# A change to a kernel

A Trainium2 kernel in raw Bass. Each change is traced through the code before it is run; then its result is given, and at the end why.

## The inputs

From the reference program:

~~~python
D_MODEL = 1024
BATCH = 1
SEQ = 256
DEPTH = 1
DEC_BATCH = 8
DEC_SEQ = 4
PAST_LEN = 2048
PAGE_SIZE = 128
A_HEADS = 8
A_HEAD_DIM = 64
A_WIDTH = A_HEADS * A_HEAD_DIM
DILATED = ((128, 1), (512, 4), (2048, 16))
WIN_MAX = max(w for w, _ in DILATED)
QB = 128
POOL_WINDOWS = (2, 4, 8, 16)
POOL_GROUPS = len(POOL_WINDOWS)
B_WIDTH = D_MODEL - A_WIDTH
POOL_GROUP_DIM = B_WIDTH // POOL_GROUPS
POOL_STATE = max(POOL_WINDOWS) - 1
MIX_IN = 3 * A_WIDTH + B_WIDTH
MIX_OUT = A_WIDTH + B_WIDTH
N_MEM = 256
X_HEADS = 4
X_HEAD_DIM = D_MODEL // X_HEADS
X_WIDTH = X_HEADS * X_HEAD_DIM
N_EXPERTS = 32
TOP_K = 4
D_FF = D_MODEL
SWIGLU_LIMIT = 7.0
SWIGLU_ALPHA = 1.702
MOE_BLOCK = 128
N_BUCKETS = 32
REL_MAX_DIST = WIN_MAX
RMS_EPS = 1e-6
NEG = -1e30
kernel_name = 'hybrid_dilated_pool_moe_decode_step'
_drawn_inputs = setup_inputs
def setup_inputs(seed: int = 0) -> dict:
    key = jax.random.key(seed)
    ks = iter(jax.random.split(key, 32))
    def nrm(shape, scale=1.0):
        return jax.random.normal(next(ks), shape, jnp.float32) * scale
    def gain(shape):
        return 1.0 + nrm(shape, 0.05)
    lb = min(WIN_MAX, PAST_LEN)
    return {
        'x_prompt': nrm((BATCH, SEQ, D_MODEL)),
        'x_sample': nrm((DEC_BATCH, DEC_SEQ, D_MODEL)),
        'cache_k_win': nrm((DEPTH, DEC_BATCH, lb, A_HEADS, A_HEAD_DIM)),
        'cache_v_win': nrm((DEPTH, DEC_BATCH, lb, A_HEADS, A_HEAD_DIM)),
        'state_pool': nrm((DEPTH, DEC_BATCH, POOL_STATE, B_WIDTH)),
        'cache_mem_k': nrm((DEPTH, DEC_BATCH, N_MEM, X_HEADS, X_HEAD_DIM)),
        'cache_mem_v': nrm((DEPTH, DEC_BATCH, N_MEM, X_HEADS, X_HEAD_DIM)),
        'mem_prompt': nrm((BATCH, N_MEM, D_MODEL)),
        'rel_bias': nrm((N_BUCKETS, A_HEADS), 0.5),
        'g_mix': gain((DEPTH, D_MODEL)),
        'w_in': nrm((DEPTH, D_MODEL, MIX_IN), D_MODEL ** -0.5),
        'w_pool': nrm((DEPTH, POOL_GROUPS, POOL_GROUP_DIM, POOL_GROUP_DIM), POOL_GROUP_DIM ** -0.5),
        'pool_scale': gain((DEPTH, B_WIDTH)),
        'w_out': nrm((DEPTH, MIX_OUT, D_MODEL), MIX_OUT ** -0.5),
        'g_mem': gain((DEPTH, D_MODEL)),
        'g_x': gain((DEPTH, D_MODEL)),
        'w_xq': nrm((DEPTH, D_MODEL, X_WIDTH), D_MODEL ** -0.5),
        'w_xk': nrm((DEPTH, D_MODEL, X_WIDTH), D_MODEL ** -0.5),
        'w_xv': nrm((DEPTH, D_MODEL, X_WIDTH), D_MODEL ** -0.5),
        'w_xo': nrm((DEPTH, X_WIDTH, D_MODEL), X_WIDTH ** -0.5),
        'g_ff': gain((DEPTH, D_MODEL)),
        'w_router': nrm((DEPTH, D_MODEL, N_EXPERTS), D_MODEL ** -0.5),
        'b_router': nrm((DEPTH, N_EXPERTS), 0.01),
        'w_gate_up': nrm((DEPTH, N_EXPERTS, D_MODEL, 2 * D_FF), D_MODEL ** -0.5),
        'b_gate_up': nrm((DEPTH, N_EXPERTS, 2 * D_FF), 0.01),
        'w_down': nrm((DEPTH, N_EXPERTS, D_FF, D_MODEL), D_FF ** -0.5),
        'b_down': nrm((DEPTH, N_EXPERTS, D_MODEL), 0.01),
        'g_final': gain((D_MODEL,)),
    }
def setup_inputs(seed=0):
    import zlib
    import numpy as np
    out = dict(_drawn_inputs(seed))
    spreads = {}
    factors = {'g_x': 3.142, 'b_gate_up': 8.0, 'b_down': 8.0}
    for name, (base, spread) in spreads.items():
        noise = np.random.default_rng([zlib.crc32(name.encode()), seed]).standard_normal(out[name].shape)
        drawn = base * np.exp(spread * noise) if base else spread * noise
        out[name] = __import__('jax').numpy.asarray(drawn.astype(out[name].dtype))
    for name, factor in factors.items():
        out[name] = (out[name] * factor).astype(out[name].dtype)
    return out
~~~

## The kernel

This version passes the check below. Parts that the changes do not touch are left out, as marked.

~~~python
import math
from contextlib import ExitStack
import concourse.bass as bass
import numpy as np
from concourse import mybir
P = 128
D = 1024
KC = D // P
SEQ, DEC_B, DEC_T = 256, 8, 4
NS = DEC_B * DEC_T
T = SEQ + NS
TOK = [(0, P), (P, P), (SEQ, NS)]
PAST = 2048
HEADS, HD = 8, 64
AW = HEADS * HD
NMEM, XH, XHD = 256, 4, 256
POOLW = (2, 4, 8, 16)
STATE = max(POOLW) - 1
# ... lines 19 to 25 left out
NEG = -1e30
EPS = 1e-6
BUCKETS = 32
TOEP = 384
# ... lines 30 to 41 left out
def constants():
# ... lines 43 to 45 left out
    toep = bias_rows(dist, np.where(ok, np.log(np.maximum(count, 1)), NEG))
# ... lines 47 to 79 left out
def build(nc, i, o):
# ... lines 81 to 84 left out
    with ctx:
        def sb(name, shape, dt=f32):
            return ctx.enter_context(nc.sbuf_tensor(name, shape, dt))
        def sem(name):
            return ctx.enter_context(nc.semaphore(name))
# ... lines 90 to 93 left out
        hn = sb("hn", [P, 3, D])
# ... lines 95 to 97 left out
        mv = sb("mv", [P, 2, D])
        att = sb("att", [P, 10112])
        scr = sb("scr", [P, 2048])
        ident = sb("ident", [P, P])
        iota = sb("iota", [P, 2 * CAP])
        ones = sb("ones", [P, P])
# ... lines 104 to 106 left out
        eps = sb("eps", [P, 1])
# ... lines 108 to 111 left out
        slimf = slim[:, :, :].rearrange("p k n -> p (k n)")
# ... lines 113 to 122 left out
        qkvn = att[:, 0:4608].rearrange("p (c t n) -> p c t n", c=3, n=AW)
        qT = att[:, 4608:5760].rearrange("p (c n) -> p c n", n=T)
        kT = att[:, 5760:6912].rearrange("p (c n) -> p c n", n=T)
        UP = STATE + SEQ
        uP = att[:, 6912:6912 + 4 * UP].rearrange("p (g n) -> p g n", n=UP)
        bias = att[:, 8000:10048].rearrange("p (h n) -> p h n", n=SEQ)
        mvf = mv[:, :, :].rearrange("p t n -> p (t n)")
        dT = mvf[:, 0:1152].rearrange("p (g n) -> p g n", n=T)
        US = STATE + DEC_T
        uS = mvf[:, 1152:1152 + 4 * DEC_B * US].rearrange("p (g b n) -> p g b n", b=DEC_B, n=US)
        unew = mvf[:, 1760:1888].rearrange("p (g n) -> p g n", n=NS)
# ... lines 134 to 139 stand in the diff
        wpool = scr[:, 1536:2048].rearrange("p (g n) -> p g n", n=P)
        sum_p = [scr[:, 0:UP], scr[:, UP:2 * UP]]
        sum_s = [scr[:, 600 + 152 * s:600 + 152 * s + 152].rearrange("p (b n) -> p b n", n=US) for s in range(2)]
        lg = [scr[:, 512 * s:512 * s + 512].rearrange("p (h n) -> p h n", n=NMEM) for s in range(2)]
        pT = [scr[:, 1024 + 512 * s:1536 + 512 * s].rearrange("p (c n) -> p c n", n=P) for s in range(2)]
        toep_sb = att[0:HEADS, 8000:8000 + TOEP]
        anti = hn[:, 2, 788:788 + P]
        S_ = [small[:, 128 * s:128 * s + 96].rearrange("p (k t h) -> p k t h", k=3, t=DEC_T) for s in range(2)]
        bs = att[:, 10048:10048 + 64]
        bsw = sb("bsw", [P, 3, DEC_T, HEADS])
        bfr = sb("bfr", [NS, DEC_B, DEC_T, HEADS])
# ... lines 151 to 159 left out
        stat = small[:, 384:440]
# ... lines 161 to 204 left out
        rest = scr[:, D:2 * D]
        MROWS = [P, P, 3 * NS]
        TURN = 7
        bank = [ctx.enter_context(nc.psum_tensor(f"bank{b}", [P, 512], f32)) for b in range(8)]
        sx_bank = bank[7]
        jobs = []
        def add(*name):
            jobs.append(name)
# ... lines 213 to 223 stand in the diff
        for c in range(3):
            add("qkv", 1, c)
        for t in range(DEC_T):
            add("qb", 0, t)
# ... lines 228 to 270 left out
        for kind, n in CROSS:
# ... lines 272 to 295 left out
        def take(pe, *name):
            b, use = place(name)
            if use:
                pe.wait_ge(bank_free[b], use)
            return bank[b], bank_full[b]
        def product(eng, *name):
            b, use = place(name)
            eng.wait_ge(bank_full[b], use + 1)
            return bank[b], bank_free[b]
# ... lines 305 to 307 left out
        loaded = {}
        def load(eng, name, out, in_):
            eng.dma_start(out, in_).then_inc(loaded[name], 16)
        for n in ("x0", "x1", "x2", "rel", "cbias", "cfresh", "cfirst", "ident", "before", "iota", "gcol", "wr",
                  "state", "wpool", "pscale", "toep", "mem", "expert", "diag", "xdiag", "braw0", "braw1", "braw2", "brow", "bdn",
                  "gfin", "anti"):
            loaded[n] = sem(f"loaded_{n}")
# ... lines 315 to 326 left out
        toep_out = sem("toep_out")
        consts = sem("consts")
        cleared = sem("cleared")
# ... lines 330 to 335 stand in the diff
        scaled = sem("scaled")
        scored = sem("scored")
        gmax = sem("gmax")
# ... lines 339 to 357 left out
        stored = {n: sem(f"stored_{n}") for n in ("copies", "kv", "pool", "mk", "mv", "y")}
        dve_done = sem("dve_done")
        act_done = sem("act_done")
# ... lines 361 to 377 left out
        for b in range(DEC_B):
            for src, dst in (("cache_k_win", "k_win_sample"), ("cache_v_win", "v_win_sample")):
                for h in range(2):
                    pieces.append(tuple(ap.rearrange("s h d -> (s h d)").rearrange("(c j a n) -> c a j n", c=2, a=16, j=8)[h]
                                        for ap in (o[dst][0, b, 0:KEEP], i[src][0, b, DEC_T:PAST])))
# ... lines 383 to 385 left out
        SLIM = ["w_xk", "w_xv", "w_out", "w_xq", "w_xo"]
        LEAVES = [0, 4, 1, 5, 2, 6, 3, 7]
        SLIM_LAST = [("mk", 1, 1), ("mv", 1, 1), ("out", 2), ("xq", 7), None]
# ... lines 389 to 403 stand in the diff
            load(sp, "wpool", wpool, i["w_pool"][0].rearrange("g c e -> c g e"))
            load(sp, "pscale", pscale[:, :], i["pool_scale_col"])
            load(sp, "iota", iota[:, :], i["c_iota"])
# ... lines 407 to 423 left out
                for r in range(3):
                    sp.dma_start(dst[r:P:4, 4:8, :], far[r]).then_inc(s, 16)
            sp.wait_ge(cleared, 1)
# ... lines 427 to 432 stand in the diff
            copy(COPIES.pop(0))
            sp.wait_ge(toep_out, 16)
            skew = bass.AP(toep_dram.tensor, 0, [[1, P], [TOEP, HEADS], [1, SEQ]])
            load(sp, "toep", bias, skew)
# ... lines 437 to 495 left out
            sp.wait_ge(stored["mv"], 16)
# ... lines 497 to 536 left out
        def _(pool):
            step = [0]
            def link(ins):
                step[0] += 1
                ins.then_inc(pool_done, 1)
                pool.wait_ge(pool_done, step[0])
            nc.gpsimd.memset(ones[:, :], 1.0).then_inc(consts, 1)
            nc.gpsimd.memset(kfirst[:, 4:8, :], 0.0).then_inc(cleared, 1)
            pool.dma_start(o["pool_sample"][0, :, 0:STATE - DEC_T, :], i["state_pool"][0, :, DEC_T:STATE, :]).then_inc(stored["pool"], 16)
# ... lines 546 to 551 left out
            pool.dma_start(o["pool_prompt"][0, 0], pool_rows[0:STATE, 0:512]).then_inc(stored["pool"], 16)
            read_out(pool, "uts")
            pool.dma_start(o["pool_sample"][0, :, STATE - DEC_T:STATE, :], pool_rows[:, 512:1024]).then_inc(stored["pool"], 16)
            for b in range(DEC_B):
                pool.wait_ge(scored, b + 1)
                nc.gpsimd.partition_all_reduce(gm, mx, P, bass.bass_isa.ReduceOp.max).then_inc(gmax, 1)
                if b == 0:
                    for c, (kp, ks) in ((1, ("k_win_prompt", "k_win_sample")), (2, ("v_win_prompt", "v_win_sample"))):
                        read_out(pool, "qkv", 0, c), read_out(pool, "qkv", 1, c), read_out(pool, "qkv", 2)
                        pool.dma_start(o[kp][0, 0].rearrange("(t p) h d -> p t (h d)", p=P), qkvn[:, c, 0:2, :]).then_inc(stored["kv"], 16)
                        pool.dma_start(o[ks][0, :, KEEP:PAST].rearrange("b t h d -> b t (h d)"),
                                       qkvn[0:NS, c, 2, :]).then_inc(stored["kv"], 16)
                pool.wait_ge(zpart, b + 1)
                nc.gpsimd.partition_all_reduce(zz, zs, P, bass.bass_isa.ReduceOp.add).then_inc(zall, 1)
                if b in (3, 4):
                    if b == 3:
# ... lines 568 to 570 left out
                        pool.dma_start(o["mem_k_prompt"][0, 0].rearrange("(p t) h d -> p t (h d)", p=P),
                                       hn[:, 0:2, :]).then_inc(stored["mk"], 16)
# ... lines 573 to 575 left out
            pool.dma_start(o["mem_v_prompt"][0, 0].rearrange("(p t) h d -> p t (h d)", p=P), mv[:, :, :]).then_inc(stored["mv"], 16)
            for s in range(3):
                pool.wait_ge(loaded[f"braw{s}"], 16)
# ... lines 579 to 582 left out
            for s in (1, 2):
                link(nc.gpsimd.tensor_copy(parts[32 * s:32 * s + 32, :], braw[32 * s:32 * s + 32, :]))
            link(nc.gpsimd.tensor_tensor(braw[64:96, :], braw[64:96, :], parts[64:96, :], ALU.subtract))
            nc.gpsimd.tensor_copy(parts[64:96, :], braw[64:96, :]).then_inc(parts_in, 1)
# ... lines 587 to 593 stand in the diff
            link(nc.gpsimd.tensor_tensor(rest, rest, hparts[0][:, 1, :], ALU.subtract))
            link(nc.gpsimd.tensor_copy(hparts[0][:, 2, :], rest))
            pool.wait_ge(tall, 1)
            pool.wait_ge(stored["mv"], 16)
            link(nc.gpsimd.tensor_copy(hparts2, hn[0:96, 2, :]))
            for s in (1, 2):
                r = slice(NS * s, NS * s + NS)
                link(nc.gpsimd.tensor_tensor(hn[r, 2, :], hn[r, 2, :], hparts2[r, :], ALU.subtract))
                link(nc.gpsimd.tensor_copy(hparts2[r, :], hn[r, 2, :]))
# ... lines 603 to 609 stand in the diff
                c = slice(512 * h, 512 * h + 512)
                link(nc.gpsimd.tensor_copy(hparts[1][:, 0, c], hn[:, 1, c]))
                link(nc.gpsimd.tensor_tensor(rest[:, c], hn[:, 1, c], hparts[1][:, 0, c], ALU.subtract))
                link(nc.gpsimd.tensor_copy(hparts[1][:, 1, c], rest[:, c]))
# ... lines 614 to 619 left out
            pool.wait_ge(stored["mv"], 16)
        @block.scalar
        def _(act):
            A = nc.scalar.activation
            step = [0]
            def link(ins):
                step[0] += 1
                ins.then_inc(act_done, 1)
                act.wait_ge(act_done, step[0])
            def root(col, n, src, junk, wait_eps=False):
# ... lines 630 to 650 stand in the diff
                for s in range(4):
                    ins = A(win[32 * s:32 * s + 32, 8, :], win[96:128, s, :], ACT.Copy)
                ins.then_inc(done, 1)
            def late_keys(b):
# ... lines 655 to 659 left out
            def turned_in(t):
                t0, n = TOK[t]
                for name, dst in (("trq", qT), ("trk", kT)):
                    ps, s = product(act, name, t)
                    A(dst[:, :, t0:t0 + n], ps[:, :].rearrange("p (c n) -> p c n", n=P)[:, :, 0:n], ACT.Copy).then_inc(s, 1)
# ... lines 665 to 669 left out
            for c in range(3):
                ins = A(qkvn[0:NS, c, 2, :], ps[NS * c:NS * c + NS, :], ACT.Copy, scale=HD ** -0.5 if c == 0 else 1.0)
            ins.then_inc(s, 1)
            ps, s = product(act, "utp")
            A(pool_rows[0:STATE, 0:512], ps[0:STATE, :], ACT.Copy).then_inc(s, 1)
            ps, s = product(act, "uts")
            A(pool_rows[:, 512:1024], ps[0:NS, :], ACT.Copy).then_inc(s, 1)
            turned_in(2), turned_in(0)
            act.wait_ge(loaded["pscale"], 16)
# ... lines 679 to 687 stand in the diff
                nk = P * (UNITS[u][1] + 1)
                act.wait_ge(summed, 2 * u + 2)
                for h in range(2):
                    A(lg[u % 2][:, h, 0:nk], lg[u % 2][:, h, 0:nk], ACT.Exp, bias=stat[:, 8 + 4 * (u % 2) + h:9 + 4 * (u % 2) + h],
                      accum_out=stat[:, 10 + 4 * (u % 2) + h:11 + 4 * (u % 2) + h]).then_inc(expd, 1)
            def unit_pt(u):
                w = 2 * P * (UNITS[u][1] + 1)
                ps, s = product(act, "pt", u)
                A(pT[u % 2].rearrange("p c n -> p (c n)")[:, 0:w], ps[:, 0:w], ACT.Copy).then_inc(s, 1)
            def unit_out(u):
                hp, qt = UNITS[u]
                ps, s = product(act, "o", u)
                A(tb[:, hp, P * qt:P * qt + P], ps[:, 0:P], ACT.Copy).then_inc(s, 1)
            def fill(name):
                kind, t, h = name
                ps, s = product(act, *name)
                if kind == "trm":
                    for c in range(4):
                        ins = A(ta[:, 4 * h + c, P * t:P * t + P], ps[:, P * c:P * c + P], ACT.Copy,
# ... lines 707 to 717 stand in the diff
            def sample_out(b):
                ps, s = product(act, "pvt", b)
                c0 = SEQ + DEC_T * b
# ... lines 721 to 726 stand in the diff
            for b in range(1, DEC_B):
                unit_pt(b - 1)
                if b >= 2:
                    sample_out(b - 2)
# ... lines 731 to 753 left out
            def keys_in(b):
                for m in range(2):
                    ps, s = product(act, "trck", b, m, 0)
                    A(ktm[b % 2][:, 0:4, P * m:P * m + P], ps[:, :].rearrange("p (c n) -> p c n", n=P), ACT.Copy).then_inc(s, 1)
            act.wait_ge(stored["kv"], 64)
            keys_in(0), keys_in(1)
            for c in range(8):
                ps, s = product(act, "xq", c)
                A(tb[:, c, :], ps[:, 0:T], ACT.Copy, scale=XHD ** -0.5).then_inc(s, 1)
            def prompt_exp(u):
                act.wait_ge(summed, 17 + u)
                ps, _ = product(act, "xs", u)
                A(lg[u % 2][:, 0, :], ps[:, 0:256], ACT.Exp, bias=stat[:, 8 + 4 * (u % 2):9 + 4 * (u % 2)],
                  accum_out=stat[:, 10 + 4 * (u % 2):11 + 4 * (u % 2)]).then_inc(expd, 1)
                b_, _ = place(("xs", u))
                A(lg[u % 2][:, 1, :], ps[:, 256:512], ACT.Exp, bias=stat[:, 9 + 4 * (u % 2):10 + 4 * (u % 2)],
                  accum_out=stat[:, 11 + 4 * (u % 2):12 + 4 * (u % 2)]).then_inc(bank_free[b_], 1)
            def prompt_pt(u):
                ps, s = product(act, "xpt", u)
                A(pT[u % 2].rearrange("p c n -> p (c n)"), ps[:, :], ACT.Copy).then_inc(s, 1)
            def prompt_out(u):
                hp, qt = XUNITS[u]
                ps, s = product(act, "xo_", u)
                A(ta[:, 4 * hp:4 * hp + 4, P * qt:P * qt + P], ps[:, :].rearrange("p (c n) -> p c n", n=P), ACT.Copy).then_inc(s, 1)
            for kind, n in CROSS:
# ... lines 779 to 783 left out
                elif kind == "xpt":
                    if n == 2:
                        act.wait_ge(xmax_in, 1)
                        A(px, sx_bank[:, 0:NMEM], ACT.Exp, bias=stat[:, 40:41], accum_out=stat[:, 41:42]).then_inc(xexp, 1)
# ... lines 788 to 797 left out
            for g in range(2):
                ps, s = product(act, "pvxt", g)
                A(ta[:, :, SEQ + 16 * g:SEQ + 16 * g + 16], ps[:, 0:128].rearrange("p (c n) -> p c n", n=16), ACT.Copy).then_inc(s, 1)
            for t in ROUTED:
                n = TOK[t][1]
                for part in ([("xo", t, 0), ("xo", t, 1)] if t < 2 else [("xo", 2)]):
# ... lines 804 to 810 stand in the diff
            act.wait_ge(toph, 1)
            for t, (t0, n) in enumerate(TOK):
                A(gate[0:n, t, :], top[0:n, t, 0:4], ACT.Exp, bias=stat[0:n, 20 + t:21 + t], accum_out=stat[0:n, 24 + t:25 + t]).then_inc(gexp, 1)
            act.wait_ge(gt_full, 1)
            A(gT, bank_b[0:EXPERTS, 0:T], ACT.Copy).then_inc(gt_in, 1)
            act.wait_ge(most_in, 1)
            crowd = act.value_load(most[0:1, 0:1], min_val=0, max_val=T)
            act.sem_inc(y_read, 1)
            def step_(n, i, pair):
                act.wait_ge(gc_in, n + 1)
                A(sg, gc, ACT.Sigmoid, scale=1.702).then_inc(sg_in, 1)
                if i % 2:
                    act.wait_ge(back_full, pair + 1)
                    A(back[i // 2], bank_b[:, 0:T], ACT.Copy).then_inc(back_in, 1)
                act.wait_ge(at_full, n + 1)
                A(aT.rearrange("p j h n -> p (j h n)"), bank_t[:, :], ACT.Copy).then_inc(at_in, 1)
# ... lines 827 to 844 left out
        def _(dve):
            V = nc.vector
            step = [0]
            def link(ins):
                step[0] += 1
                ins.then_inc(dve_done, 1)
                dve.wait_ge(dve_done, step[0])
            def inverse_root(col, n, count):
                dve.wait_ge(squares, count)
                r, v, w = stat[0:n, col:col + 1], meansq[0:n, col:col + 1], meansq[0:n, 40:41]
                V.tensor_scalar(v, v, 1.0 / D, EPS, ALU.mult, ALU.add)
                link(V.reciprocal(r, r))
                link(V.tensor_tensor(w, r, r, ALU.mult))
                link(V.tensor_tensor(w, w, v, ALU.mult))
                link(V.tensor_scalar(w, w, -0.5, 1.5, ALU.mult, ALU.add))
                link(V.tensor_tensor(r, r, w, ALU.mult))
            def norm(col, n, src, dst, count):
                inverse_root(col, n, count)
                V.tensor_scalar(dst, src, stat[0:n, col:col + 1], None, ALU.mult).then_inc(normed, 1)
            def norm_turned(t, n, count):
                norm(16 + t, n, x[0:n, t, :].rearrange("n (p k) -> n k p", k=KC), hn[0:n, t, :].rearrange("n (k p) -> n k p", p=P), count)
            def gained(name, dst, col, tiles=(0, 1, 2)):
                for t in tiles:
                    t0, n = TOK[t]
                    for h in range(2):
                        ps, s = product(dve, name, t, h)
                        V.tensor_tensor(dst[:, 4 * h:4 * h + 4, t0:t0 + n], ps[:, :].rearrange("p (c n) -> p c n", n=P)[:, :, 0:n],
                                        col[:, 4 * h:4 * h + 4].unsqueeze(2).broadcast_to([P, 4, n]), ALU.mult).then_inc(s, 1)
            V.memset(eps[:, :], EPS).then_inc(consts, 1)
# ... lines 874 to 891 stand in the diff
            read_out(dve, "state")
            for g, w in enumerate(POOLW):
                sp_, ss_ = uP[:, g, :], uS[:, g]
                m, turn = 1, 0
                while m < w:
                    dp, dss = sum_p[turn], sum_s[turn]
                    V.tensor_tensor(dp[:, 2 * m - 1:UP], sp_[:, 2 * m - 1:UP], sp_[:, m - 1:UP - m], ALU.add)
                    link(V.tensor_tensor(dss[:, :, 2 * m - 1:US], ss_[:, :, 2 * m - 1:US], ss_[:, :, m - 1:US - m], ALU.add))
# ... lines 900 to 907 left out
                dve.sem_inc(pooled, 1)
# ... lines 909 to 918 left out
            def logits(u):
# ... lines 920 to 924 left out
                for h in range(2):
                    ps, s = product(dve, "s", u, h)
                    V.tensor_tensor(lg[u % 2][:, h, 0:nk], ps[:, 0:nk], bias[:, 2 * hp + h, SEQ - nk:SEQ], ALU.add).then_inc(s, 1)
                for h in range(2):
                    read_out(dve, "s", u, h)
                    c = 8 + 4 * (u % 2) + h
                    V.tensor_reduce(stat[:, c:c + 1], lg[u % 2][:, h, 0:nk], AX.X, ALU.max, negate=True).then_inc(summed, 1)
            def share(u, n, nk):
                c = 10 + 4 * (u % 2)
                link(V.reciprocal(stat[:, c:c + 2], stat[:, c:c + 2]))
                V.tensor_tensor(lg[u % 2][:, :, 0:nk], lg[u % 2][:, :, 0:nk],
                                stat[:, c:c + 2].unsqueeze(2).broadcast_to([P, 2, nk]), ALU.mult).then_inc(scaled, 1)
            def shift(b):
# ... lines 938 to 943 left out
                dve.sem_inc(shifted, 1)
# ... lines 945 to 947 left out
            def shares(b):
                dve.wait_ge(zall, b + 1)
                link(V.reciprocal(zz, zz))
                V.tensor_tensor(pr[:, :, :, :].rearrange("p k t h -> p k (t h)"), pr[:, :, :, :].rearrange("p k t h -> p k (t h)"),
                                zz.unsqueeze(1).broadcast_to([P, 4, 32]), ALU.mult).then_inc(prob, 1)
            def keep(b):
# ... lines 954 to 956 left out
                else:
                    dve.wait_ge(loaded["diag"], 16)
                ps, s = product(dve, "pv", b)
                V.tensor_tensor(kept, ps[:, :], own[:, 0:AW], ALU.mult).then_inc(s, 1)
            def row(b, t):
# ... lines 962 to 965 left out
                V.tensor_tensor(pd[:, 2, :], kw[:, 8, :], ps[:, :], ALU.mult).then_inc(s, 1)
                read_out(dve, "qb", b, t)
                link(V.tensor_reduce(S_[b % 2][:, :, t, :], pd.rearrange("p k (h d) -> p k h d", d=HD), AX.X, ALU.add))
            def largest_score(b):
                s = S_[b % 2]
                link(V.tensor_tensor(s, s, bsw[:, :, :, :], ALU.add))
                link(V.tensor_reduce(mx, s.rearrange("p k t h -> p (t h) k"), AX.X, ALU.max))
                V.tensor_tensor(mx[0:NS, :], mx[0:NS, :], bfr[:, b, :, :].rearrange("p t h -> p (t h)"), ALU.max).then_inc(scored, 1)
            for h in range(2):
# ... lines 975 to 980 stand in the diff
                row(0, t)
# ... lines 982 to 989 stand in the diff
                dve.wait_ge(bank_full[b_], use + 1)
            logits(0)
            for b in range(1, DEC_B):
# ... lines 993 to 996 left out
                for t in range(DEC_T):
# ... lines 998 to 1041 left out
            for c in range(8):
                read_out(dve, "xq", c)
                V.tensor_copy(qm[:, QB * c:QB * c + QB].rearrange("p (b n) -> p b n", b=DEC_B)[:, :, 0:DEC_T],
                              tb[:, c, SEQ:T].rearrange("p (b t) -> p b t", t=DEC_T)).then_inc(qm_in, 1)
            def xmax(u):
# ... lines 1047 to 1051 left out
                V.tensor_reduce(stat[:, c:c + 2], ps[:, :].rearrange("p (h n) -> p h n", n=NMEM), AX.X, ALU.max, negate=True).then_inc(summed, 1)
# ... lines 1053 to 1065 left out
            V.tensor_reduce(stat[:, 40:41], sx_bank[:, 0:NMEM], AX.X, ALU.max, negate=True).then_inc(xmax_in, 1)
# ... lines 1067 to 1069 left out
            V.tensor_scalar(px, px, stat[:, 41:42], None, ALU.mult).then_inc(xprob, 1)
            V.memset(pxT.rearrange("p m b n -> p (m b n)"), 0.0).then_inc(xprob, 1)
            xshare(3)
            dve.wait_ge(loaded["xdiag"], 16)
            for g in range(2):
                for h in range(2):
                    ps, s = product(dve, "pvx", g, h)
                    V.tensor_tensor(xkept[g][:, 512 * h:512 * h + 512], ps[:, :], xown[:, 512 * h:512 * h + 512], ALU.mult).then_inc(s, 1)
# ... lines 1078 to 1097 left out
            dve.wait_ge(loaded["iota"], 16)
# ... lines 1099 to 1123 left out
            dve.sem_inc(s, 1)
            dve.sem_inc(most_in, 1)
            def evac_xe(half, buf, bk=bank_x):
                V.tensor_tensor(xe[buf][:, 4 * half:4 * half + 4, :], bk[:, :].rearrange("p (k n) -> p k n", n=2 * CAP),
                                gff[:, 4 * half:4 * half + 4].unsqueeze(2).broadcast_to([P, 4, 2 * CAP]), ALU.mult).then_inc(xe_in, 1)
            dve.wait_ge(loaded["expert"], 16)
            V.tensor_scalar(pick, ones[0:96, 0:CAP], expert1[:, 0:1], None, ALU.mult).then_inc(pick_in, 1)
# ... lines 1131 to 1137 left out
            dve.sem_inc(toph, 1)
# ... lines 1139 to 1150 left out
            dve.sem_inc(z_read, 1)
            def add_back(pair, q, last=False):
# ... lines 1153 to 1164 left out
                if last and q in (1, 2, 4):
                    dve.wait_ge(z_read, 5 * (pair + 1) + q + 2)
                    dve.sem_inc(xsum, 1)
            def step_(n, e, i, pair):
# ... lines 1169 to 1181 left out
                V.scalar_tensor_tensor(out=gu, in0=uc, scalar=1.0, in1=gc, op0=ALU.add, op1=ALU.mult).then_inc(gu_in, 1)
                dve.wait_ge(gu_in, n + 1)
                dve.wait_ge(sg_in, n + 1)
                V.tensor_tensor(act_.rearrange("p (j i) -> p i j", j=4), gu.rearrange("p (i j) -> p i j", j=4),
                                sg.rearrange("p (i j) -> p i j", j=4), ALU.mult).then_inc(a_in, 1)
                V.tensor_scalar(pick, ones[0:96, 0:CAP], expert1[:, ds(n + 1, 1)], None, ALU.mult).then_inc(pick_in, 1)
# ... lines 1188 to 1206 left out
            dve.wait_ge(loaded["gfin"], 16)
            for c, t in enumerate(LAST):
                n = TOK[t][1]
                inverse_root(32 + t, n, 12 + c)
                V.scalar_tensor_tensor(out=xout[t][0:n, :], in0=x[0:n, t, :], scalar=stat[0:n, 32 + t:33 + t], in1=gfin[0:n, :],
                                       op0=ALU.mult, op1=ALU.mult).then_inc(fin, 1)
        @block.tensor
        def _(pe):
            M = nc.tensor.matmul
            TR = nc.tensor.transpose
            def transposes(name, count, tiles=(0, 1, 2)):
                for t in tiles:
                    t0, n = TOK[t]
                    pe.wait_ge(normed, count + t)
                    for h in range(2):
                        ps, s = take(pe, name, t, h)
                        for c in range(4):
# ... lines 1224 to 1230 stand in the diff
            tk = [take(pe, "qkv", 0, c) for c in range(3)]
            for k in range(KC):
                pe.wait_ge(wide_in[k], 16)
                for c in range(4):
                    ins = M(tu[c][0][:, 0:T], wide[:, k, 1536 + P * c:1536 + P * c + P], ta[:, k, :], start=k == 0, stop=k == KC - 1)
                    if k == KC - 1:
                        ins.then_inc(tu[c][1], 1)
                for c in range(3):
# ... lines 1239 to 1261 stand in the diff
            for c in range(4):
                ins = TR(ps[:, ns * c:ns * c + ns], state[:, P * c:P * c + P], ident[0:ns, 0:ns])
            ins.then_inc(s, 1)
            ps, s = take(pe, "qkv", 2)
            for k in range(KC):
                for c in range(3):
                    ins = M(ps[NS * c:NS * c + NS, :], ta[:, k, SEQ:T], wide[:, k, 512 * c:512 * c + 512], start=k == 0, stop=k == KC - 1)
# ... lines 1269 to 1279 left out
            def turn_rows(t):
                t0, n = TOK[t]
# ... lines 1282 to 1297 left out
            pe.wait_ge(loaded["anti"], 16)
            turn_rows(0)
            pe.wait_ge(loaded["wpool"], 16)
            for g in range(4):
                pe.wait_ge(pooled, g + 1)
                ps, s = take(pe, "pool", g)
                M(ps[:, 0:T], wpool[:, g, :], dT[:, g, :], start=True, stop=True).then_inc(s, 1)
            def row(b, t):
# ... lines 1306 to 1312 stand in the diff
                    ins = M(tk[c][0][:, :], ta[:, k, P:2 * P], wide[:, k, 512 * c:512 * c + 512], start=k == 0, stop=k == KC - 1)
                    if k == KC - 1:
                        ins.then_inc(tk[c][1], 1)
                if k < KC - 1:
                    ins.then_inc(w_read, 1)
                for t in ROWS_AT.get(k, ()):
# ... lines 1319 to 1321 left out
            def scores(u):
                hp, qt = UNITS[u]
                nk = P * (qt + 1)
                for h in range(2):
                    ps, s = take(pe, "s", u, h)
                    r = slice(64 * h, 64 * h + 64)
                    M(ps[:, 0:nk], qT[r, hp, P * qt:P * qt + P], kT[r, hp, 0:nk], start=True, stop=True).then_inc(s, 1)
# ... lines 1329 to 1349 left out
            def rows_times(name, t, left, n, t0, halves=2):
                if t == 2:
# ... lines 1352 to 1361 left out
                    if name == "out":
                        b_, use = place((name, 2))
                        pe.wait_ge(bank_full[b_], use + 1)
                        pe.sem_inc(out_used, 1)
                    return
                tk = [take(pe, name, t, h) for h in range(2)]
                for k in range(KC):
                    if t == 0:
                        pe.wait_ge(slim_in[k], 16 * round_[0])
                    for h in range(2):
                        ins = M(tk[h][0][0:n, :], left[:, k, t0:t0 + n], slim[:, k, 512 * h:512 * h + 512], start=k == 0, stop=k == KC - 1)
                        if k == KC - 1:
                            ins.then_inc(tk[h][1], 1)
            round_ = [1]
# ... lines 1376 to 1382 stand in the diff
                    ins.then_inc(s, 1)
                elif kind in ("mk", "mv"):
                    if h == 0:
                        read_out(pe, "trm", t, 0), read_out(pe, "trm", t, 1)
                    ps, s = take(pe, *name)
                    for k in range(KC):
                        if t == 0 and h == 0:
                            pe.wait_ge(slim_in[k], 16 if kind == "mk" else 32)
                        ins = M(ps[:, :], ta[:, k, P * t:P * t + P], slim[:, k, 512 * h:512 * h + 512], start=k == 0, stop=k == KC - 1)
# ... lines 1392 to 1447 left out
            rows_times("out", 2, tb, NS, SEQ)
            def turn_keys(b):
                pe.wait_ge(ck_in[b % 4], 16 * (b // 4 + 1))
                for m in range(2):
                    for h in range(2):
                        ps, s = take(pe, "trck", b, m, h)
                        for c in range(4):
# ... lines 1455 to 1461 stand in the diff
                ps, s = take(pe, "xq", c)
                for k in range(KC):
                    if c == 0:
                        pe.wait_ge(slim_in[k], 64)
                    ins = M(ps[:, 0:T], slim[:, k, P * c:P * c + P], ta[:, k, :], start=k == 0, stop=k == KC - 1)
# ... lines 1467 to 1535 left out
            pe.wait_ge(loaded["xdiag"], 16)
# ... lines 1537 to 1544 left out
            pe.sem_inc(wide_used, 8)
# ... lines 1546 to 1549 left out
            def route(t):
                t0, n = TOK[t]
# ... lines 1552 to 1555 left out
                M(ps[0:n, 0:EXPERTS], ones[0:1, 0:n], brow, start=False, stop=True).then_inc(s, 1)
# ... lines 1557 to 1564 left out
            def position(t):
                n = TOK[t][1]
                at = ROUTED.index(t)
                pe.wait_ge(hots, at + 1)
                ps, s = take(pe, "pos", t)
                for t_ in ROUTED[:at]:
                    m = TOK[t_][1]
                    M(ps[0:n, 0:EXPERTS], ones[0:m, 0:n], msk[0:m, t_, :], start=t_ == 0, stop=False)
                M(ps[0:n, 0:EXPERTS], before[0:n, 0:n], msk[0:n, t, :], start=at == 0, stop=True).then_inc(s, 1)
            rows_times("xo", 0, ta, P, 0)
# ... lines 1575 to 1587 stand in the diff
            pe.sem_inc(slim_used, 1)
# ... lines 1589 to 1595 stand in the diff
            for t, (t0, n) in enumerate(TOK):
                ins = M(ps[0:1, 0:EXPERTS], ones[0:n, 0:1], msk[0:n, t, :], start=t == 0, stop=t == 2)
            ins.then_inc(s, 1)
            def gather(n, half, bk=bank_x):
                for k in range(4 * half, 4 * half + 4):
                    c = 2 * CAP * (k % 4)
                    for t in range(2):
                        for s in range(3):
                            M(bk[:, c:c + 2 * CAP], hparts[t][:, s, P * k:P * k + P], onehot[:, t, :], start=t == 0 and s == 0, stop=False)
# ... lines 1605 to 1615 left out
            def give_back(pair, q, buf, first=False):
                t, h = BACK[q]
                t0, m = TOK[t]
                if q == 0 and first:
                    pe.wait_ge(gt_in, 1)
                    pe.wait_ge(loaded["bdn"], 16)
# ... lines 1622 to 1707 left out
def kernel(**inputs):
# ... lines 1709 to 1714 left out
    cols = [_np.asarray(inputs[n])[0].reshape(KC, P).T for n in ("g_mix", "g_mem", "g_x", "g_ff")]
# ... lines 1716 to 1719 left out
    ins = {n: nc.dram_tensor(f"in_{n}", a.shape, _mybir.dt.from_np(a.dtype), kind="ExternalInput").ap() for n, a in arrays.items()}
# ... lines 1721 to 1724 left out
~~~

## The check

Each version is built for the chip and then run in the instruction-level simulator with its race detector on. The run must end, and the outputs must be finite and agree with the reference within bounds. A version can fail by a data race, a semaphore race, a deadlock, NaN or inf, wrong values, a read of memory that it has not written, or a refusal by the build. The simulator fills memory that was never written with NaN and refuses most reads of bytes that still belong to an earlier tile.

## Change 1, to the kernel above

~~~diff
--- before.py
+++ after.py
@@ -134,6 +134,8 @@
         mkTf = mkT[:, :, :].rearrange("p k n -> p (k n)")
         cb = mkTf[0:33, 0:TOEP + 10 * P]
         rb = mkTf[0:33, 1300:1308]
+        rdiag = mkTf[:, 1312:1568].rearrange("p (t n) -> p t n", t=2)
+        rrow = mkTf[:, 1568:1824]
         wr = mkTf[:, 0:256].rearrange("p (k n) -> p k n", n=EXPERTS)
         before = mkTf[:, 256:384]
         state = scr[0:DEC_B * STATE, 1024:1536]
@@ -213,11 +215,12 @@
         for t in range(3):
             for h in range(2):
                 add("tr1", t, h)
+        add("toep")
         for c in range(4):
             add("u", c)
         for c in range(3):
             add("qkv", 0, c)
-        add("bias_w"), add("bias_f"), add("toep"), add("state"), add("qkv", 2)
+        add("state"), add("qkv", 2)
         add("utp"), add("uts"), add("trq", 2), add("trk", 2), add("fresh", 0), add("fresh", 1), add("trq", 0), add("trk", 0)
         for g in range(4):
             add("pool", g)
@@ -330,6 +333,10 @@
         squares = sem("squares")
         normed = sem("normed")
         rb_rep = sem("rb_rep")
+        rooted = sem("rooted")
+        rdiag_in = sem("rdiag_in")
+        front_full = sem("front_full")
+        rrow_in = sem("rrow_in")
         pooled = sem("pooled")
         summed = sem("summed")
         expd = sem("expd")
@@ -389,15 +396,16 @@
         block = ctx.enter_context(nc.Block())
         @block.sync
         def _(sp):
-            for t, (t0, n) in enumerate(TOK):
+            load(sp, "ident", ident[:, :], i["c_ident"])
+            for t in (0, 2, 1):
+                t0, n = TOK[t]
                 src = i["x_prompt"][0, t0:t0 + n, :] if t < 2 else i["x_sample"].rearrange("b t d -> (b t) d")
                 load(sp, f"x{t}", x[0:n, t, :], src)
-            load(sp, "ident", ident[:, :], i["c_ident"])
             load(sp, "gcol", gcol[:, :, :], i["g_all"])
             load(sp, "rel", rb[0:BUCKETS, :], i["rel_bias"])
+            load(sp, "cbias", cb[:, 0:TOEP + 6 * P + 4 * NS], i["c_bias"])
             for k in range(KC):
                 sp.dma_start(wide[:, k, :], w_in[k]).then_inc(wide_in[k], 16)
-            load(sp, "cbias", cb[:, 0:TOEP + 6 * P + 4 * NS], i["c_bias"])
             load(sp, "cfresh", fmask[:, :], i["c_fresh"])
             load(sp, "state", state, i["state_pool"][0].rearrange("b s d -> (b s) d"))
             load(sp, "cfirst", bs, i["c_first"])
@@ -427,6 +435,7 @@
             window(kfirst, i["cache_k_win"], 0, k_in[0])
             b, use = place(("tr1", 2, 1))
             sp.wait_ge(bank_full[b], use + 1)
+            sp.wait_ge(squares, 3)
             load(sp, "mem", hn[:, 0:2, :], i["mem_prompt"][0].rearrange("(p t) d -> p t d", p=P))
             load(sp, "diag", own, i["c_diag"])
             load(sp, "anti", anti, i["c_anti"])
@@ -587,7 +596,7 @@
             pool.wait_ge(parts_in, 1)
             b_, use = place(("pvxt", 1))
             pool.wait_ge(bank_full[b_], use + 1)
-            pool.wait_ge(normed, 9)
+            pool.wait_ge(normed, 5)
             link(nc.gpsimd.tensor_copy(hparts[0][:, 0, :], hn[:, 0, :]))
             link(nc.gpsimd.tensor_tensor(rest, hn[:, 0, :], hparts[0][:, 0, :], ALU.subtract))
             link(nc.gpsimd.tensor_copy(hparts[0][:, 1, :], rest))
@@ -603,7 +612,7 @@
             link(nc.gpsimd.tensor_tensor(hn[64:96, 2, :], hn[64:96, 2, :], hparts2[64:96, :], ALU.subtract))
             nc.gpsimd.tensor_copy(hparts2[64:96, :], hn[64:96, 2, :]).then_inc(hparts_in, 1)
             pool.wait_ge(hparts_in, 1)
-            pool.wait_ge(normed, 11)
+            pool.wait_ge(normed, 7)
             b_, use = place(("xo", 1, 1))
             pool.wait_ge(bank_full[b_], use + 1)
             for h in range(2):
@@ -630,21 +639,22 @@
                 link(A(junk, src, ACT.Square, accum_out=meansq[0:n, col:col + 1]))
                 A(stat[0:n, col:col + 1], meansq[0:n, col:col + 1], ACT.Sqrt, bias=eps[0:n, :], scale=1.0 / D).then_inc(squares, 1)
             act.wait_ge(consts, 2)
-            for t, (t0, n) in enumerate(TOK):
+            link(A(stat[:, 35:36], eps[:, :], ACT.Sqrt))
+            for t in (2, 0, 1):
+                n = TOK[t][1]
                 act.wait_ge(loaded[f"x{t}"], 16)
                 root(t, n, x[0:n, t, :], hn[0:n, t, :])
             def rows_out(t):
                 for c in range(3):
                     ps, s = product(act, "qkv", t, c)
-                    A(qkvn[:, c, t, :], ps[:, :], ACT.Copy, scale=HD ** -0.5 if c == 0 else 1.0).then_inc(s, 1)
-            for c in range(4):
-                ps, s = product(act, "u", c)
-                A(uP[:, c, STATE:UP], ps[:, 0:SEQ], ACT.Copy)
-                link(A(unew[:, c, :], ps[:, SEQ:T], ACT.Copy))
-                A(uS[:, c, :, STATE:US], ps[:, SEQ:T].rearrange("p (b t) -> p b t", t=DEC_T), ACT.Copy).then_inc(s, 1)
-            rows_out(0)
+                    A(qkvn[:, c, t, :], ps[:, :], ACT.Copy, scale=stat[:, 28 + t:29 + t] if c == 0 else stat[:, t:t + 1]).then_inc(s, 1)
             ps, s = product(act, "toep")
             A(toep_sb, ps[0:HEADS, 0:TOEP], ACT.Copy).then_inc(s, 1)
+            act.wait_ge(loaded["mem"], 16)
+            for t in range(2):
+                root(3 + t, P, hn[:, t, :], slimf[:, 512:512 + D])
+            act.wait_ge(rooted, 1)
+            rows_out(0)
             ps, s = product(act, "state")
             A(uS[:, :, :, 0:STATE], ps[:, 0:480].rearrange("p (g b n) -> p g b n", g=4, n=STATE), ACT.Copy).then_inc(s, 1)
             def late_rows(win, done):
@@ -679,9 +689,6 @@
             for g in range(4):
                 ps, s = product(act, "pool", g)
                 A(tb[:, 4 + g, :], ps[:, 0:T], ACT.Copy, scale=pscale[:, g:g + 1]).then_inc(s, 1)
-            act.wait_ge(loaded["mem"], 16)
-            for t in range(2):
-                root(3 + t, P, hn[:, t, :], mkTf[:, 0:D] if t == 0 else mkTf[:, D:2 * D])
             rows_out(1)
             turned_in(1)
             def unit_exp(u):
@@ -707,11 +714,11 @@
                                 scale=gcol[:, 1, 4 * h + c:4 * h + c + 1])
                     ins.then_inc(s, 1)
                 elif kind == "mk":
-                    A(hn[:, t, 512 * h:512 * h + 512], ps[:, :], ACT.Copy).then_inc(s, 1)
+                    A(hn[:, t, 512 * h:512 * h + 512], ps[:, :], ACT.Copy, scale=stat[:, 3 + t:4 + t]).then_inc(s, 1)
                 elif kind == "trmk":
                     A(mkT[:, 4 * h:4 * h + 4, P * t:P * t + P], ps[:, :].rearrange("p (c n) -> p c n", n=P), ACT.Copy).then_inc(s, 1)
                 else:
-                    A(mv[:, t, 512 * h:512 * h + 512], ps[:, :], ACT.Copy).then_inc(s, 1)
+                    A(mv[:, t, 512 * h:512 * h + 512], ps[:, :], ACT.Copy, scale=stat[:, 3 + t:4 + t]).then_inc(s, 1)
             def sample_exp(b):
                 act.wait_ge(shifted, b + 1)
                 A(pr[:, :, :, :], pp[:, :, :, :], ACT.Exp).then_inc(sexp, 1)
@@ -721,6 +728,7 @@
                 A(tb[:, 0:4, c0:c0 + DEC_T], ps[:, 0:16].rearrange("p (c t) -> p c t", t=DEC_T), ACT.Copy).then_inc(s, 1)
             unit_exp(0)
             late_keys(1)
+            act.wait_ge(rooted, 2)
             for lot in range(2):
                 for f in FILL[0, lot]:
                     fill(f)
@@ -804,7 +812,7 @@
                     read_out(act, *part)
                 root(16 + t, n, x[0:n, t, :], hn[0:n, t, :])
                 if t == 2:
-                    act.wait_ge(normed, 10)
+                    act.wait_ge(normed, 6)
                     for c in (1, 2):
                         ins = A(hn[NS * c:NS * c + NS, 2, :], hn[0:NS, 2, :], ACT.Copy)
                     ins.then_inc(tall, 1)
@@ -874,18 +882,31 @@
             V.memset(uP[:, :, 0:STATE], 0.0)
             V.memset(pp[:, 3, :, :], NEG)
             V.memset(rb[32:33, :], 1.0).then_inc(rb_rep, 1)
-            for t, (t0, n) in enumerate(TOK):
-                norm(t, n, x[0:n, t, :], hn[0:n, t, :], t + 1)
+            norm(2, NS, x[0:NS, 2, :], hn[0:NS, 2, :], 1)
             dve.wait_ge(loaded["gcol"], 16)
             gained("tr1", ta, gcol[:, 0, :])
-            ps, s = product(dve, "bias_w")
-            V.tensor_copy(bsw[:, :, :, :].rearrange("p k t h -> p (k t h)"), ps[:, 0:96]).then_inc(s, 1)
-            ps, s = product(dve, "bias_f")
+            for t in range(2):
+                inverse_root(t, P, 2 + t)
+                read = V.tensor_scalar(stat[:, 28 + t:29 + t], stat[:, t:t + 1], HD ** -0.5, None, ALU.mult)
+                if t == 1:
+                    read.then_inc(rooted, 1)
+                ins = V.tensor_scalar(rdiag[:, t, :], ident[:, :], stat[:, t:t + 1], None, ALU.mult)
+            ins.then_inc(rdiag_in, 1)
+            dve.wait_ge(front_full, 1)
+            V.tensor_copy(rrow, sx_bank[:, 0:SEQ]).then_inc(rrow_in, 1)
+            V.tensor_copy(bsw[:, 0:2, :, :], sx_bank[:, 256:272].rearrange("p (k h) -> p k h", h=HEADS).unsqueeze(2).broadcast_to([P, 2, DEC_T, HEADS]))
+            V.tensor_copy(bsw[:, 2, :, :], sx_bank[:, 272:304].rearrange("p (t h) -> p t h", h=HEADS))
             dve.wait_ge(loaded["cfresh"], 16)
             for b in range(DEC_B):
-                ins = V.tensor_tensor(bfr[:, b, :, :], ps[0:NS, 0:32].rearrange("p (t h) -> p t h", h=HEADS),
+                ins = V.tensor_tensor(bfr[:, b, :, :], sx_bank[0:NS, 304:336].rearrange("p (t h) -> p t h", h=HEADS),
                                       fmask[:, 4 * b:4 * b + 4].unsqueeze(2).broadcast_to([NS, DEC_T, HEADS]), ALU.add)
-            ins.then_inc(s, 1)
+            link(ins)
+            dve.wait_ge(rrow_in, 1)
+            for c in range(4):
+                ps, s = product(dve, "u", c)
+                V.tensor_tensor(uP[:, c, STATE:UP], ps[:, 0:SEQ], rrow, ALU.mult)
+                link(V.tensor_copy(unew[:, c, :], ps[:, SEQ:T]))
+                V.tensor_copy(uS[:, c, :, STATE:US], ps[:, SEQ:T].rearrange("p (b t) -> p b t", t=DEC_T)).then_inc(s, 1)
             dve.wait_ge(loaded["cfirst"], 16)
             for c in range(4):
                 read_out(dve, "u", c)
@@ -975,6 +996,9 @@
                 ps, s = product(dve, "fresh", h)
                 dst = bfr[:, :, :, :].rearrange("p b t (c h) -> p h c (b t)", h=2)[:, h]
                 V.tensor_tensor(dst, dst, ps[0:NS, 0:128].rearrange("p (c q) -> p c q", q=NS), ALU.add).then_inc(s, 1)
+            for t in range(2):
+                inverse_root(3 + t, P, 4 + t)
+            dve.sem_inc(rooted, 1)
             dve.wait_ge(k_in[0], 64)
             dve.wait_ge(late_k, 1)
             for t in range(DEC_T):
@@ -982,8 +1006,6 @@
             for h in range(2):
                 read_out(dve, "fresh", h)
             largest_score(0)
-            for t in range(2):
-                norm(3 + t, P, hn[:, t, :], hn[:, t, :], 4 + t)
             dve.wait_ge(loaded["toep"], 16)
             for g in range(4):
                 b_, use = place(("pool", g))
@@ -1224,7 +1246,28 @@
                             ins = TR(ps[:, P * c:P * c + n], hn[0:n, t, 512 * h + P * c:512 * h + P * c + P], ident[0:n, 0:n])
                         ins.then_inc(s, 1)
             pe.wait_ge(loaded["ident"], 16)
-            transposes("tr1", 1)
+            for t, (t0, n) in enumerate(TOK):
+                if t < 2:
+                    pe.wait_ge(loaded[f"x{t}"], 16)
+                else:
+                    pe.wait_ge(normed, 1)
+                for h in range(2):
+                    ps, s = take(pe, "tr1", t, h)
+                    for c in range(4):
+                        cols = slice(512 * h + P * c, 512 * h + P * c + P)
+                        ins = TR(ps[:, P * c:P * c + n], x[0:n, t, cols] if t < 2 else hn[0:n, t, cols], ident[0:n, 0:n])
+                    ins.then_inc(s, 1)
+            pe.wait_ge(loaded["cbias"], 16)
+            pe.wait_ge(loaded["rel"], 16)
+            pe.wait_ge(rb_rep, 1)
+            for kind in range(6):
+                c = TOEP + P * kind
+                M(sx_bank[:, 256 + 8 * kind:264 + 8 * kind], cb[:, c:c + P], rb, start=True, stop=True)
+            for t in range(DEC_T):
+                c = TOEP + 6 * P + NS * t
+                M(sx_bank[0:NS, 304 + 8 * t:312 + 8 * t], cb[:, c:c + NS], rb, start=True, stop=True)
+            ps, s = take(pe, "toep")
+            M(ps[0:HEADS, 0:TOEP], rb, cb[:, 0:TOEP], start=True, stop=True).then_inc(s, 1)
             for t in range(3):
                 read_out(pe, "tr1", t, 0), read_out(pe, "tr1", t, 1)
             tu = [take(pe, "u", c) for c in range(4)]
@@ -1239,23 +1282,11 @@
                     ins = M(tk[c][0][:, :], ta[:, k, 0:P], wide[:, k, 512 * c:512 * c + 512], start=k == 0, stop=k == KC - 1)
                     if k == KC - 1:
                         ins.then_inc(tk[c][1], 1)
-            pe.wait_ge(loaded["cbias"], 16)
-            pe.wait_ge(loaded["rel"], 16)
-            pe.wait_ge(rb_rep, 1)
-            cw = [cb[:, TOEP + P * s:TOEP + P * s + P] for s in range(6)]
-            ps, s = take(pe, "bias_w")
-            for kind in range(3):
-                for t in range(DEC_T):
-                    c = 32 * kind + 8 * t
-                    ins = M(ps[:, c:c + 8], cw[kind if kind < 2 else 2 + t], rb, start=True, stop=True)
-            ins.then_inc(s, 1)
-            ps, s = take(pe, "bias_f")
-            for t in range(DEC_T):
-                c = TOEP + 6 * P + NS * t
-                ins = M(ps[0:NS, 8 * t:8 * t + 8], cb[:, c:c + NS], rb, start=True, stop=True)
-            ins.then_inc(s, 1)
-            ps, s = take(pe, "toep")
-            M(ps[0:HEADS, 0:TOEP], rb, cb[:, 0:TOEP], start=True, stop=True).then_inc(s, 1)
+                if k == 0:
+                    pe.wait_ge(rdiag_in, 1)
+                    for t in range(2):
+                        ins = M(sx_bank[:, P * t:P * t + P], ones[:, :], rdiag[:, t, :], start=True, stop=True)
+                    ins.then_inc(front_full, 1)
             pe.wait_ge(loaded["state"], 16)
             ps, s = take(pe, "state")
             ns = DEC_B * STATE
@@ -1306,7 +1337,7 @@
                 ps, s = take(pe, "qb", b, t)
                 r = DEC_T * b + t
                 M(ps[:, :], rowsel[:, r:r + 1].broadcast_to([96, P]), qparts, start=True, stop=True).then_inc(s, 1)
-            ROWS_AT = {1: (0, 1), 3: (2,), 4: (3,)}
+            ROWS_AT = {0: (0, 1), 2: (2,), 3: (3,)}
             tk = [take(pe, "qkv", 1, c) for c in range(3)]
             for k in range(KC):
                 for c in range(3):
@@ -1376,7 +1407,6 @@
             def fill(name):
                 kind, t, h = name
                 if kind == "trm":
-                    pe.wait_ge(normed, 4 + t)
                     ps, s = take(pe, *name)
                     for c in range(4):
                         ins = TR(ps[:, P * c:P * c + P], hn[:, t, 512 * h + P * c:512 * h + P * c + P], ident[:, :])
@@ -1455,7 +1485,7 @@
                             ins = TR(ps[:, P * c:P * c + P], cmem[b % 4][:, m, 512 * h + P * c:512 * h + P * c + P], ident[:, :])
                         ins.then_inc(s, 1)
             turn_keys(0), turn_keys(1)
-            transposes("tr2", 6)
+            transposes("tr2", 2)
             for t in range(3):
                 read_out(pe, "tr2", t, 0), read_out(pe, "tr2", t, 1)
             for c in range(8):
@@ -1575,13 +1605,13 @@
             rows_times("xo", 2, ta, NS, SEQ)
             tile1 = [take(pe, "xo", 1, 0)]
             half_times(0, range(KC))
-            transposes("tr3", 9, (0,))
+            transposes("tr3", 5, (0,))
             tile1.append(take(pe, "xo", 1, 1))
             half_times(1, range(KC // 2))
             pe.wait_ge(loaded["wr"], 16)
             pe.wait_ge(loaded["brow"], 16)
             route(0)
-            transposes("tr3", 8, (2,))
+            transposes("tr3", 4, (2,))
             half_times(1, range(KC // 2, KC))
             b_, use = place(("xo", 1, 1))
             pe.wait_ge(bank_full[b_], use + 1)
@@ -1589,7 +1619,7 @@
             route(2)
             pe.wait_ge(loaded["before"], 16)
             position(0), position(2)
-            transposes("tr3", 10, (1,))
+            transposes("tr3", 6, (1,))
             route(1)
             position(1)
             ps, s = take(pe, "count")
~~~

### Trace

1. Hunks in order.
- `rdiag = mkTf[:, 1312:1568]` and `rrow = mkTf[:, 1568:1824]` are new views.
- Jobs: `toep` moves ahead of `u`; `bias_w` and `bias_f` go.
- Semaphores `rooted`, `rdiag_in`, `front_full`, `rrow_in` are added.
- SP: `ident` first, x in order 0, 2, 1; `cbias` before `wide`; `mem` also waits `squares` 3.
- GpSimd: `normed` 9 to 5 and 11 to 7.
- ACT: a Sqrt into `stat[:, 35:36]`, roots in order 2, 0, 1, `u` evacuation removed, row scales from `stat`, mem roots earlier with junk in `slimf[:, 512:1536]`, scales on `mk`/`mv`, `normed` 10 to 6.
- DVE: only the sample tile is normalised; it builds `rdiag`, `rrow`, `bsw`, `bfr` and evacuates `u`; the mem norm becomes two inverse roots.
- PE: `tr1` reads raw x for prompt tiles; bias products go to `sx_bank`; `rdiag` products run at k = 0; `ROWS_AT`, `trm` and the transpose counts change.

2. `squares` counts. ACT increments for tile 2, 0, 1, then mem 0 and 1: values 1 to 5. DVE uses `norm(2, ..., 1)`, `inverse_root(t, P, 2 + t)` giving 2 and 3, then `4 + t` giving 4 and 5. Each wait names the right tile. Later counts still start after 5, so the unchanged `12 + c` agrees.

3. `normed` counts. Five increments become one, so every later value falls by 4. `tr2` waits 2, 3, 4; `tr3` waits 5 for tile 0, 4 + 2 = 6 for tile 2, 6 + 1 = 7 for tile 1. GpSimd's 5 and 7 and ACT's 6 match. Closed.

4. Is the algebra kept? Prompt columns of `ta` are now g·x without the root factor. Rows of `qkv` 0 and 1 are tokens, and `rows_out` multiplies by `stat[:, t:t + 1]`, with `HD ** -0.5` folded into column 28 + t for q. `u` has tokens on the free axis: `ones.T @ rdiag` puts r[n] in every partition, and `rrow` multiplies `ps[:, 0:SEQ]`. Sample tokens stay normalised through `hn`, so `qkv` 2, `unew` and `uS` need no factor. For mem, gain is applied in `trm`, and the row factor in `mk` and `mv`. Values agree.

5. Bytes in `mkTf`. `cbias` fills columns 0 to 384 + 768 + 128 = 1280; `rb` is 1300:1308; `rdiag` starts at 1312; `rrow` ends at 1824 of 2048. All are disjoint, although the view `cb` reaches 1664: the last column used is 1280. `trmk` writes `mkT` later on ACT behind `act.wait_ge(rooted, 2)`, which DVE raises after all its `rrow` reads. Closed.

6. Bank 7. Do the new products collide with rotating jobs? `TURN = 7` and `sx_bank = bank[7]`. Kinds 0 and 1 fill 256:272, kinds 2 to 5 fill 272:304, the four fresh rows fill 304:336, `rdiag` fills 0:256. Each is a complete one-matmul group; the Trainium skill's PSUM page says `first_mm` clears bits, not data, so earlier columns survive. `front_full` is on the last product, and the same skill states that matmuls complete in program order; DVE reads only after that wait. DVE's copy of 256:272 with a broadcast over t reproduces the removed loop, where kinds below 2 ignored t.

7. Who writes `ones` and `ident` before their new uses? PE waits `rdiag_in`; DVE reached that after `squares` 3, and ACT after `consts` 2, so `ones` is ordered. DVE reads `ident` after `gained("tr1")`, whose banks PE filled after `loaded["ident"]`. `rooted` 1 is on the second write of columns 28 and 29; both roots were linked earlier.

8. Rotation. If the order is plain modulo 7: `tr1` takes banks 0 to 5, `toep` 6, `u` 0 to 3, `qkv` 0 takes 4, 5, 6, `state` 0, `qkv` 2 takes 1. `qkv` 0 thus needs `toep` freed, which ACT does before waiting for `mem`. Does the k = 0 wait close a cycle? PE waits `rdiag_in`; DVE needs only `tr1` and `squares` 3, both already produced. `state` needs `u` 0 freed: DVE gets there after `front_full`, `cfresh` and local links. `mem` needs `tr1` and `squares` 3. No cycle. From `state` on, all jobs shift by the same two places, so their distances are unchanged.

9. Removed waits. `trm` no longer waits `normed`; who orders PE behind the `mem` load? ACT frees `state` only after `loaded["mem"]` and the roots. Under modulo 7, `fresh` 1 reuses bank 0 after that, so its `take` carries the order. PE also needs `qkvn` rows, evacuated after those roots, before turning them. The `mem` load overwrites junk in `hn[:, 0:2]` only after `squares` 3, and `anti` overwrites `hn[:, 2]` after `tr1` 2 1 is full. Closed.

10. `u` on DVE. `tensor_tensor` takes one PSUM and one SBUF input, which is legal. `rrow` is waited for by `rrow_in`. `uP` and `unew` precede the linked copy, and the `uS` copy raises the bank's free count, the same count that `read_out(dve, "u", c)` uses by name.

11. `ROWS_AT` at 0, 2, 3 takes `qb` earlier. Each needs a pool bank, freed by ACT before `rows_out(1)`; pool evacuation does not need `qkv` 1. The job order is kept. `rooted` 2 comes after DVE's fifth `squares` wait, and ACT asks for it after `unit_exp(0)`, which DVE feeds later in its own stream without needing fills. No cycle.

12. Junk in `slimf[:, 512:1536]`: does another owner hold it? Both squares are linked on ACT, so they do not clash with each other. The views of `slimf` and the first `w_xk` load are in lines left out; whether that load waits long enough cannot be settled here. `rooted` 2 comes before `row(0, t)` on DVE, so a slim load gated by first-row work would be ordered. No printed line shows a clash.

13. Weighing: counts, algebra, banks and orders close. The riskiest new access is the ACT junk write into `slimf`, which no printed line orders against the slim loads; the riskiest printed one is PE's raw read of `hn` in `trm`, closed by `act.wait_ge(loaded["mem"], 16)` ahead of the `state` evacuation. The forecast is a pass, with a data race on `slim` as the leading alternative.

Verdict before the run: it passes the check (chance of passing: 75 in 100).

### Result

The version passed the check. It also gave the right result on a Trainium2 chip.

## Why change 1 passed

A near version failed with a data race:

~~~text
RaceCondition: Single-core race (core 0)
WRITE(hn) without proper synchronization with prior op WRITE(hn) which is Activation instruction #4, but this WRITE is only synchronized with Activation instructions through #3. The current op is SDMA packets on HWDGE queue of SP (qSPDynamicHW) engines 0,1,2,3,4,5,6,7,8,9,10,11,12,13,14,15 (#25 on engine 0).
Prior Instruction I-584 : ACT Activation wait:S[loaded_x0]>=16 out=[dt.float32@hn_set:[[3072, 128], [1, 1024]], dt.float32@meansq_set:[[41, 128], [1, 1]]] in=[dt.float32@x_set:[[3072, 128], [1, 1024]], 0, 1, 0] func=ActivationFunctionType.Square  update:S[act_done]++1
[cut]
~~~

From that version to this one:

~~~diff
--- before.py
+++ after.py
@@ -436,4 +436,5 @@
             b, use = place(("tr1", 2, 1))
             sp.wait_ge(bank_full[b], use + 1)
+            sp.wait_ge(squares, 3)
             load(sp, "mem", hn[:, 0:2, :], i["mem_prompt"][0].rearrange("(p t) d -> p t d", p=P))
             load(sp, "diag", own, i["c_diag"])
~~~

The tightest place is the `mem` load into `hn[:, 0:2, :]`. ACT's `root` uses `hn[0:n, t, :]` as the junk output of a Square, and the order is now `for t in (2, 0, 1)`.

In the starting kernel, `transposes("tr1", 1)` read `hn` for all three tiles behind `normed`, and each `norm` waited on `squares`. A full `tr1` 2 1 bank therefore implied that every junk write was finished. Now the prompt transposes read `x` behind only the `ident` and `x` loads, and the sample tile needs `pe.wait_ge(normed, 1)`, hence `squares` 1. The bank wait proves tile 2's root only.

The near version lacked `sp.wait_ge(squares, 3)`. Its message fits: ACT #1 is the extra Sqrt, #2 and #3 are tile 2's Square and Sqrt, and #4 is tile 0's Square waiting on `loaded_x0`. The SP DMA was synchronized through #3. That the current DMA is the `mem` load is likely; the message prints no destination slice.

With the line, count 3 comes from tile 1's Sqrt, and each Sqrt is issued after its linked Square, so both junk writes are complete. The deciding rule comes from the code and the message: of other engines' work, a bank wait orders only what its producer waited for.

The trace in hindsight. Step 9 decided it: "only after `squares` 3" is the true guard, though the step does not say what the bank wait had lost.

Step 8, "DVE needs only `tr1` and `squares` 3", is false: DVE also has `dve.wait_ge(loaded["gcol"], 16)`. SP issues that load with no printed wait before it, so no cycle follows.

Step 10, "`uP` and `unew` precede the linked copy", is false: the `unew` copy is itself the linked one; only `uP` precedes it.

Step 5, "the last column used is 1280", is off by one: 1280 is the end bound, and the last column is 1279; the columns used stay disjoint.

Step 12 rested on left-out lines. The pass settles its `slimf` doubt for the simulator's race detector. Step 13 ranked that doubt and `trm` above the `mem` load. The chip's right result agrees with the forecast.

To carry over. When a consumer stops reading a buffer and reads the source instead, recheck every later overwrite whose wait relied on that consumer. Count which scratch writes by other engines the wait still covers, especially after their order is changed.
